# A change to a kernel

A Trainium2 kernel in raw Bass. Each change is traced through the code before it is run; then its result is given, and at the end why.

## The inputs

From the reference program:

~~~python
D_MODEL = 1024
BATCH = 1
SEQ = 256
DEPTH = 1
D_MIX = D_MODEL
N_MIXERS = 4
GROUP_W = D_MIX // N_MIXERS
CONF_KERNEL = 31
CONF_GROUPS = 4
GN_EPS = 1e-5
SCONV_KERNEL = 3
ATT_HEADS = 4
HEAD_DIM = GROUP_W // ATT_HEADS
MOBA_BLOCK = 256
MOBA_TOP_K = 3
Q_BLOCK = 128
LRU_BLOCKS = 4
LRU_BLOCK_W = GROUP_W // LRU_BLOCKS
LRU_CONV = 4
LRU_C = 8.0
D_FF = 4 * D_MODEL
RMS_EPS = 1e-6
CONF_COLS = 2 * GROUP_W
SC_COLS = 3 * GROUP_W
ATT_COLS = 3 * GROUP_W
LRU_COLS = 2 * GROUP_W
IN_COLS = CONF_COLS + SC_COLS + ATT_COLS + LRU_COLS
DEPTH_2 = 2
N_META = 16
N_A_LAYERS = DEPTH_2 // 2
N_B_LAYERS = DEPTH_2 - N_A_LAYERS
POOL_WINDOWS = (2, 4, 8, 16)
POOL_GROUP = D_MODEL // len(POOL_WINDOWS)
SB_HEADS = 16
SB_HEAD_DIM = D_MODEL // SB_HEADS
PEER_HEADS = 8
PEER_N_KEYS = 128
PEER_N_EXPERTS = PEER_N_KEYS * PEER_N_KEYS
PEER_TOPK = 16
PEER_QUERY_DIM = 256
PEER_HALF = PEER_QUERY_DIM // 2
PEER_CHUNK = 16
EPS = 1e-6
_drawn_inputs = setup_inputs
def setup_inputs(seed=0):
    out = dict(first_inputs(seed))
    for name, value in second_inputs(seed + 1).items():
        if name != "x":
            out[name + "_2"] = value
    return out
def setup_inputs(seed=0):
    import zlib
    import numpy as np
    out = dict(_drawn_inputs(seed))
    spreads = {}
    factors = {'conf_dw_b': 2.699,
     'conf_gn_b': 4.446,
     'lru_ba': 8.0,
     'lru_bx': 8.0,
     'norm_mix_2': 6.02,
     'norm_ffn_2': 3.685,
     'kv_norm_2': 6.039,
     'k_norm_2': 8.0,
     'q_norm_2': 8.0}
    for name, (base, spread) in spreads.items():
        noise = np.random.default_rng([zlib.crc32(name.encode()), seed]).standard_normal(out[name].shape)
        drawn = base * np.exp(spread * noise) if base else spread * noise
        out[name] = __import__('jax').numpy.asarray(drawn.astype(out[name].dtype))
    for name, factor in factors.items():
        out[name] = (out[name] * factor).astype(out[name].dtype)
    return out
~~~

## The kernel

This version passes the check below. Parts that the changes do not touch are left out, as marked.

~~~python
import math
from contextlib import ExitStack
import concourse.bass as bass
from concourse import mybir
F32, BF16 = mybir.dt.float32, mybir.dt.bfloat16
I32, U32 = mybir.dt.int32, mybir.dt.uint32
ALU = mybir.AluOpType
ACT = mybir.ActivationFunctionType
X = mybir.AxisListType.X
P = 128
BANK = 512
D = 1024
KD = D // P
T = 256
NT = T // P
META = 16
L = META + T
GW = 256
NC = GW // P
DFF = 4096
CHUNK = 512
FT = CHUNK // P
CONF_K, SC_K, LRU_K = 31, 3, 4
ATT_H, HD = 4, 64
LRU_C = 8.0
EPS, GN_EPS = 1e-6, 1e-5
PH, KEYS, TOPK = 8, 128, 16
EXPERTS = KEYS * KEYS
RING = 8
RING_W = 6
DEEP = 4
NEG = -1.0e30
MASKED = -3.0e38
POOL_GROUPS = 4
# ... lines 35 to 39 left out
V_CHAN = V_LAM + NC
G_PREMIX, G_PREMLP, G_MIX0, G_KV, G_MIX1 = (V_CHAN + KD * i for i in range(5))
# ... lines 42 to 44 left out
VECS = V_Q + 1
def program(nc, x, pre_mix_g, w_in, conf_dw_w, conf_dw_b, conf_gn_g, conf_gn_b, sconv_w, lru_conv_w,
# ... lines 47 to 50 left out
    with ctx:
# ... lines 52 to 54 left out
        def S(name):
            if name not in named:
                named[name] = nc.alloc_semaphore(name=name)
                count[name] = 0
            return named[name]
# ... lines 60 to 65 left out
        def step(engine, instruction, signals):
            instruction.then_inc(S(signals), 1)
            count[signals] += 1
            engine.wait_ge(S(signals), count[signals])
        W = 16912
        big = sb("big", [P, W + 16384])
        h = sb("residual", [P, 3, D])
        hn = sb("normed", [P, NT, D])
        ua = sb("ua", [P, 18 * 256])
        sc = sb("sc", [P, 17 * 256])
        gb = sb("gain_rows", [P, 2, D])
        vec = sb("vectors", [P, VECS])
        ident = sb("ident", [P, P])
# ... lines 79 to 81 left out
        half_col = sb("half", [P, 1])
        stats = sb("stats", [P, 12])
# ... lines 84 to 88 left out
        sel32 = sb("sel32", [P, 32])
        sel16 = sb("sel16", [P, META])
        head_sums = sb("head_sums", [P, 24])
        ratio = sb("ratio", [P, POOL_GROUPS, META])
        ratio_i = sb("ratio_i", [P, META], I32)
        work = sb("work", [P, 3, 256])
# ... lines 95 to 108 left out
        iota16 = sb("iota16", [P, TOPK])
        iota16_i = sb("iota16_i", [P, TOPK], I32)
        ps = ctx.enter_context(nc.psum_tensor("ps", [P, 8 * BANK], F32))
        def bank(b, n=1):
            return ps[:, BANK * b:BANK * (b + n)]
        def cut(ap, lo, a, b):
            return ap[:, lo:lo + a * b].rearrange("p (a b) -> p a b", a=a)
# ... lines 116 to 126 left out
        spad = cut(sc, 572, NC, SC_K - 1 + T)
        xpad = cut(sc, 1088, NC, LRU_K - 1 + T)
# ... lines 129 to 135 stand in the diff
        grows = gb[:, 1, P:2 * P]
        w1b = [cut(big, 4096, KD, CHUNK), cut(big, 8192, KD, CHUNK)]
        w2b = [cut(big, 12288, FT, D), cut(big, 0, FT, D)]
        h2t = cut(ua, 0, KD, T)
# ... lines 140 to 153 stand in the diff
        unseen, seen = big[:, 16512:16512 + L], big[:, 16784:16784 + P]
        ring_w = [big[:, W + D * i:W + D * (i + 1)] for i in range(RING_W)]
# ... lines 156 to 169 left out
        keys_t1 = cut(sc, 0, 2 * PH, KEYS)
        ring_at = [8320, 10368, 12416, 14464, 2048, 4096, 0]
# ... lines 172 to 213 stand in the diff
            return [(layer, t, g, half) for g in range(QUADS) for half in range(2)]
        UNITS = tile_units(0, 0) + [(0, NT, 0, 0)] + tile_units(0, 1) + tile_units(1, 0) + tile_units(1, 1)
        META_UNIT, L0_UNITS = 8, 17
# ... lines 217 to 236 left out
        def loaded(n):
            return S(f"pair{n % RING}_loaded{n // SPLIT}")
        def loads_of(n):
# ... lines 240 to 286 stand in the diff
                if t == NT:
                    for head in range(PH):
                        last = m.matmul(to[:, P * p:P * (p + 1)], q_meta[:, p, head, :], keys_t0[:, 2 * head + p, :],
                                        start=(head == 0), stop=(head == PH - 1))
                    continue
                at = first_column(t) + TOK * g
                for j in range(QUADS):
                    hp = 2 * (QUADS * half + j) + p
                    last = m.matmul(to[TOK * j:TOK * (j + 1), P * p:P * (p + 1)], qt[:, hp, at:at + TOK],
                                    keys_t0[:, hp, :], start=True, stop=True)
            last.then_inc(S("ffn0_scores_done"), 1)
        def scores0_act(act, n):
            act.wait_ge(S("ffn0_scores_done"), n + 1)
# ... lines 300 to 331 stand in the diff
                    scores0_pe(pe, 9 + (hp - 9) // 2, 3 * PH)
# ... lines 333 to 339 stand in the diff
                    scores0_act(act, 9 + (hp - 9) // 2)
            if 2 * PH <= hp < 2 * PH + QUADS:
# ... lines 342 to 344 left out
        def scores_ready(dve, u):
            if u < L0_UNITS:
                dve.wait_ge(S("ffn0_scores_out"), SCORE_ORDER.index(u) + 1)
            else:
                _, t, _, half = UNITS[u]
                dve.wait_ge(S("f_scores_out"), 2 * t + half + 1)
        def route(dve, u, stage):
# ... lines 352 to 363 left out
            if stage < 2:
                if stage == 0:
                    scores_ready(dve, u)
                part = slice(P * stage, P * (stage + 1))
# ... lines 368 to 405 left out
        def peer_gpsimd(pool):
            rows = peer_uv.rearrange("l e d -> (l e) d")
# ... lines 408 to 415 stand in the diff
                    slots_done(pool, "v_used", n - RING + 1)
                nc.gpsimd.indirect_dma_start(
                    out=pair_row(n), out_offset=None, in_=rows,
                    in_offset=bass.IndirectOffsetOnAxis(ap=expert[:, n // TOPK % DEEP, n % TOPK:n % TOPK + 1], axis=0))\
                    .then_inc(loaded(n), 16)
        def unit_rows(pe, u):
            _, t, g, _ = UNITS[u]
# ... lines 423 to 427 left out
            for k in range(KD):
                to = bank(2 + k // 4)[:, P * (k % 4):P * (k % 4 + 1)]
# ... lines 430 to 442 left out
                pe.wait_ge(S("tile_out"), group - 1)
# ... lines 444 to 475 left out
        def slot_weight(act, n):
# ... lines 477 to 479 left out
            same, to = (sel16 if tokens == META else sel32)[:], placed[:, n % RING, 0:tokens]
# ... lines 481 to 488 left out
        def add_group(dve, u):
            v = nc.vector
            _, t, g, _ = UNITS[u]
            tokens, group = unit_tokens(u), group_of(u)
            slots_done(dve, "v_used", TOPK * (u + 1))
            for par in range(2):
                for half in range(2):
                    r = 2 * TOK * par + TOK * half
                    to = h[TOK * g:TOK * g + tokens, t, BANK * half:BANK * (half + 1)]
                    last = v.tensor_tensor(to, to, bank(group % 2)[r:r + tokens, :], ALU.add)
                dve.drain()
            last.then_inc(S("tile_out"), 1)
        def peer_vector(dve):
# ... lines 502 to 507 stand in the diff
            units = len(UNITS)
            for s in range(units):
                for j in range(4):
# ... lines 511 to 514 left out
                    if j == 1 and s >= 1 and closes_group(s - 1):
# ... lines 516 to 521 stand in the diff
                                      hnt[:, :, 0:META].unsqueeze(2).broadcast_to([P, KD, PH, META]))\
# ... lines 523 to 528 left out
        def peer_scalar(act):
            units = len(UNITS)
            gates_exp(act, 0)
            for s in range(units):
                for j in range(4):
                    x = 4 * s + j
                    for q in range(4):
                        slot_weight(act, 4 * x + q)
                        if q == 1:
                            late_queries_act(act, x)
                            for t in range(NT):
                                attend_act(act, t, x - ATTEND[t])
                        if q == 3:
                            for t in range(NT):
                                attend_y_act(act, t, x - ATTEND[t])
                        if (j, q) == (3, 0) and s + 1 < units:
                            gates_exp(act, s + 1)
# ... lines 546 to 563 left out
        CHUNKS = 48
# ... lines 565 to 575 left out
        def product(pe, t, chunk, k, src, b, meta_bank=None):
# ... lines 577 to 750 left out
                act.wait_ge(S("tile_out"), 5 if t == 0 else 9)
# ... lines 752 to 864 left out
        def attend_dve(dve, t, i):
# ... lines 866 to 941 left out
            if late == 6:
                product_done(dve, t, C_O)
# ... lines 944 to 950 stand in the diff
                     "f_normed")
        with nc.Block(no_gpsimd_drain=True) as block:
            @block.sync
            def _(sp):
                sp.dma_start(h[:, 0:NT, :], x[0].rearrange("(t p) d -> p t d", p=P)).then_inc(S("x_loaded"), 16)
                rows = [(conf_dw_w[0], CONF_K), (sconv_w[0], SC_K), (lru_conv_w[0], LRU_K), (conf_dw_b, 1),
# ... lines 957 to 1199 left out
            def _(pe):
# ... lines 1201 to 1260 left out
                for head in range(ATT_H):
                    pe.wait_ge(S("att_probs_t_out"), head + 1)
                    r, c = HD * (head % 2), head // 2
                    to = bank(6)[r:r + HD, T * c:T * (c + 1)]
# ... lines 1265 to 1270 left out
                for t, ks in ((0, (2, 3, 0, 1)), (1, (2, 3, 0, 1)), (0, (4, 5, 6, 7)), (1, (4, 5, 6, 7))):
                    for k in ks:
                        for first, signal in ((2, "y_b"), (0, "y_a"), (4, "y_c"), (6, "y_d")):
                            if k == first and t == 0:
                                pe.wait_ge(S(signal), 1)
# ... lines 1276 to 1280 left out
                for t in range(NT):
                    pe.wait_ge(S("x1_normed"), t + 1)
                    for k in range(KD):
                        last = m.transpose(bank(4 + 2 * t + k // 4)[:, P * (k % 4):P * (k % 4 + 1)],
# ... lines 1285 to 1297 stand in the diff
                        sp.dma_start(w1b[b], w1_v[:, :, bass.ds(i * (2 * CHUNK) + CHUNK * (b + 2), CHUNK)])\
                            .then_inc(S(f"w1_{b}_loaded"), 16)
                        sp.wait_ge(S("down_done"), i * (2 * FT) + FT * (b + 2))
# ... lines 1301 to 1309 stand in the diff
                        act.wait_ge(S("up_done"), i * (2 * FT) + (q + 1))
                        a.activation(relu[:, q % 2, :], bank(4 + q % FT)[:, 0:T], ACT.Relu)\
                            .then_inc(S("up_bank_free"), 1)
                        act.drain()
                        act.wait_ge(S("down_done"), i * (2 * FT) + (q + 1))
                        a.activation(act2[:, q % FT, :], relu[:, q % 2, :], ACT.Square).then_inc(S("hidden_ready"), 1)
                        act.drain()
                act.wait_ge(S("mlp_done"), 1)
                for t in range(NT):
# ... lines 1319 to 1324 stand in the diff
                def seed(b, start):
                    return m.matmul(cut(bank(b), 0, 4, P), zeros[:], zeros[:].unsqueeze(1).broadcast_to([P, 4, P]),
# ... lines 1327 to 1329 left out
                last.then_inc(S("down_done"), FT)
                pe.wait_ge(S("h2_t"), 4)
                with pe.Fori(0, DFF // CHUNK // 2) as i:
                    def up(q):
                        b = q // FT
                        if q % FT == 0:
                            pe.wait_ge(S(f"w1_{b}_loaded"), i * 16 + 16)
                        pe.wait_ge(S("up_bank_free"), i * (2 * FT) + (q + 1))
# ... lines 1338 to 1341 left out
                    def down(q):
                        b = q // FT
                        if q % FT == 0:
                            pe.wait_ge(S(f"w2_{b}_loaded"), i * 16 + 16)
                        pe.wait_ge(S("hidden_ready"), i * (2 * FT) + (q + 1))
# ... lines 1347 to 1351 left out
                        last.then_inc(S("down_done"), 1)
# ... lines 1353 to 1355 left out
                            up(q + 1)
                        down(q)
# ... lines 1358 to 1481 stand in the diff
        "lru_conv_b", "lru_wa", "lru_ba", "lru_wx", "lru_bx", "lru_lam", "w_out", "post_mix_g", "pre_mlp_g", "mlp_w1",
        "mlp_w2", "post_mlp_g", "meta_tokens_2", "norm_mix_2", "norm_ffn_2", "pool_w_2", "pool_scale_2", "kv_norm_2",
# ... lines 1484 to 1503 left out
~~~

## The check

Each version is built for the chip and then run in the instruction-level simulator with its race detector on. The run must end, and the outputs must be finite and agree with the reference within bounds. A version can fail by a data race, a semaphore race, a deadlock, NaN or inf, wrong values, a read of memory that it has not written, or a refusal by the build. The simulator fills memory that was never written with NaN and refuses most reads of bytes that still belong to an earlier tile.

## Change 1, to the kernel above

~~~diff
--- before.py
+++ after.py
@@ -129,7 +129,7 @@
         conv = cut(sc, 1606, NC, T)
         ht = cut(sc, 2118, KD, T)
         yt = hn[:, :, :].rearrange("p t (a n) -> p (t a) n", n=T)
-        tmp_m = sc[0:META, 2048:3072]
+        tmp_m = sc[0:META, 0:D]
         tmp = sc[:, 0:2048].rearrange("p (t n) -> p t n", t=NT)
         lam = [lam_s[:, NC * i:NC * (i + 1)] for i in range(6)]
         vrows = gb[:, 1, 0:P]
@@ -140,14 +140,17 @@
         relu = cut(sc, 0, 2, T)
         act2 = cut(sc, 512, 4, T)
         KV0 = META + P
-        PADL = META + L
         keys_t0 = gb[:, :, :].rearrange("p a (j n) -> p (a j) n", n=KEYS)
-        q_meta = big[:, 0:2048].rearrange("p (w h n) -> p w h n", w=2, h=PH)
-        seq = [cut(big, PADL * KD * i, KD, PADL) for i in range(3)]
+        q_meta = sc[:, 2304:4352].rearrange("p (w h n) -> p w h n", w=2, h=PH)
         hnt = cut(big, 6144, KD, L)
         pooled = cut(big, 7168, KD, L)
-        hnm = big[0:META, 9600:9600 + D]
-        poolw = cut(big, 10624, 2 * POOL_GROUPS, GW)
+        poolw = cut(big, 4096, 2 * POOL_GROUPS, GW)
+        scale_row, ffn0_row = big[:, 12288:13312], big[:, 13312:14336]
+        ffn0_rows = big[:, 9344:10368]
+        query_rows = [big[:, 2048:3072], big[:, 3072:4096]]
+        band, before = cut(ua, 2048, POOL_GROUPS, P), cut(ua, 2560, POOL_GROUPS, META)
+        meta_before, meta_band = (cut(ua[0:META], 2624 + 64 * i, POOL_GROUPS, META) for i in range(2))
+        hnm = ua[0:META, 2752:2752 + D]
         qt = cut(ua, 0, 2 * PH, L)
         scores = cut(sc, 0, 2 * PH + 1, 256)
         wq_peer = cut(big, W, KD, 2 * D)
@@ -172,42 +175,41 @@
         early_slot, late_slot = hn[:, :, :].rearrange("p t d -> p (t d)"), big[:, W + 14336:W + 16384]
         X_TILES = [(P, t, META + P * t) for t in range(NT)]
         META_TILE = (META, NT, 0)
-        def normed(t, tag="ffn0"):
-            return hnm if t == NT else hn[:, t, :]
+        FFN0_TILES = [X_TILES[0], META_TILE, X_TILES[1]]
+        def normed(t):
+            return hnm if t == NT else (ffn0_rows, hn[:, 1, :])[t]
         def tile_banks(t):
             return bank(4, 2)[0:META] if t == NT else bank(2 * t, 2)
-        def act_squares(act, tiles, after, tag):
-            for n, (rows, t, _) in enumerate(tiles):
-                if after:
-                    act.wait_ge(S(after), n + 1)
-                step(act, nc.scalar.activation(ua[0:rows, 0:D], h[0:rows, t, :], ACT.Square,
-                                               accum_out=stats[0:rows, t:t + 1]), tag + "_squares")
-                act_root_mean(act, rows, t, tag)
+        def act_squares(act, rows, t, tag, scratch):
+            step(act, nc.scalar.activation(scratch[0:rows], h[0:rows, t, :], ACT.Square,
+                                           accum_out=stats[0:rows, t:t + 1]), tag + "_squares")
+            act_root_mean(act, rows, t, tag)
         def act_root_mean(act, rows, t, tag):
             step(act, nc.scalar.activation(stats[0:rows, 6 + t:7 + t], stats[0:rows, t:t + 1], ACT.Sqrt, scale=1.0 / D,
                                            bias=eps_col[0:rows]), tag + "_std")
         def dve_inverse_rms(dve, n, rows, t, tag):
             dve.wait_ge(S(tag + "_std"), n + 1)
             step(dve, nc.vector.reciprocal(stats[0:rows, 9 + t:10 + t], stats[0:rows, 6 + t:7 + t]), tag + "_inverse")
-        def transposed_bank(t, tag):
-            return 2 * t
-        def pe_transposes(pe, tiles, tag, before=0):
-            for n, (rows, t, _) in enumerate(tiles, before):
-                pe.wait_ge(S(tag + "_normed"), n + 1)
-                for k in range(KD):
-                    b = transposed_bank(t, tag)
-                    to = bank(b)[:, META * k:META * (k + 1)] if t == NT else \
-                        bank(b + k // 4)[:, P * (k % 4):P * (k % 4 + 1)]
-                    last = nc.tensor.transpose(to, normed(t, tag)[0:rows, P * k:P * (k + 1)], ident[0:rows, 0:rows])
-                last.then_inc(S(tag + "_t"), 1)
-        def transposed(tiles, tag="ffn"):
-            for n, (rows, t, at) in enumerate(tiles):
-                b = transposed_bank(t, tag)
-                if t == NT:
-                    yield n, cut(bank(b), 0, KD, META), 0, KD, at, META
-                else:
-                    for j in range(2):
-                        yield n, cut(bank(b + j), 0, 4, P), 4 * j, 4, at, P
+        FFN0_BANK = (0, 4, 2)
+        def ffn0_transposes(pe, n):
+            rows, t, _ = FFN0_TILES[n]
+            b = FFN0_BANK[t]
+            pe.wait_ge(S("ffn0_normed"), n + 1)
+            for k in range(KD):
+                to = bank(b)[:, META * k:META * (k + 1)] if t == NT else \
+                    bank(b + k // 4)[:, P * (k % 4):P * (k % 4 + 1)]
+                last = nc.tensor.transpose(to, normed(t)[0:rows, P * k:P * (k + 1)], ident[0:rows, 0:rows])
+            last.then_inc(S("ffn0_t"), 1)
+        def ffn0_transposes_out(dve, n):
+            _, t, at = FFN0_TILES[n]
+            b = FFN0_BANK[t]
+            dve.wait_ge(S("ffn0_t"), n + 1)
+            if t == NT:
+                nc.vector.tensor_copy(hnt[:, :, 0:META], cut(bank(b), 0, KD, META)).then_inc(S("ffn0_t_out"), 1)
+                return
+            for j in range(2):
+                nc.vector.tensor_copy(hnt[:, 4 * j:4 * j + 4, at:at + P], cut(bank(b + j), 0, 4, P))\
+                    .then_inc(S("ffn0_t_out"), 1)
         QUADS = 4
         TOK = P // QUADS
         def tile_units(layer, t):
@@ -240,47 +242,70 @@
             return 16 * (n % SPLIT // RING + 1)
         rows_x = bank(2, 2)
         meta_spread = cut(ua, 0, KD, P)
-        LAYER0_TILES = [X_TILES[0], META_TILE]
-        def peer_norm_dve(dve, last_rows):
-            v = nc.vector
-            def norm(n, rows, t):
-                dve_inverse_rms(dve, n, rows, t, "ffn0")
-                step(dve, v.scalar_tensor_tensor(normed(t)[0:rows], h[0:rows, t, :], stats[0:rows, 9 + t:10 + t],
-                                                 gb[0:rows, 1, :], ALU.mult, ALU.mult), "ffn0_normed")
-            dve.wait_ge(S("gain1_loaded"), 32)
-            for n, (rows, t, _) in enumerate(LAYER0_TILES):
-                norm(n, rows, t)
-            for n, psum, k, blocks, at, cols in transposed(LAYER0_TILES):
-                dve.wait_ge(S("ffn0_t"), n + 1)
-                v.tensor_copy(hnt[:, k:k + blocks, at:at + cols], psum).then_inc(S("ffn0_t_out"), 1)
-            last_rows()
-            norm(2, P, 1)
-            for _, psum, k, blocks, at, cols in transposed(X_TILES[1:]):
-                dve.wait_ge(S("ffn0_t"), 3)
-                v.tensor_copy(hnt[:, k:k + blocks, at:at + cols], psum).then_inc(S("ffn0_t_out"), 1)
+        def ffn0_norm(dve, n):
+            rows, t, _ = FFN0_TILES[n]
+            dve_inverse_rms(dve, n, rows, t, "ffn0")
+            step(dve, nc.vector.scalar_tensor_tensor(normed(t)[0:rows], h[0:rows, t, :], stats[0:rows, 9 + t:10 + t],
+                                                     ffn0_row[0:rows], ALU.mult, ALU.mult), "ffn0_normed")
         SCORE_ORDER = [0, 1, 2, 3, 4, 5, 6, 7, META_UNIT, 9, 11, 13, 15, 10, 12, 14, 16]
+        def query_rows_pe(pe, half):
+            if half:
+                pe.wait_ge(S("ffn0_scores_out"), 1)
+            for b in range(2):
+                at = D * half + BANK * b
+                for k in range(KD):
+                    last = nc.tensor.matmul(bank(6 + b), hnt[:, k, META:META + P], wq_peer[:, k, at:at + BANK],
+                                            start=(k == 0), stop=(k == KD - 1))
+                last.then_inc(S("q_rows_done"), 1)
+        def query_rows_act(act, half):
+            for b in range(2):
+                act.wait_ge(S("q_rows_done"), 2 * half + b + 1)
+                nc.scalar.activation(query_rows[half][:, BANK * b:BANK * (b + 1)], bank(6 + b), ACT.Copy)\
+                    .then_inc(S("q_rows"), 1)
+        def query_columns_pe(pe, half):
+            if half:
+                pe.wait_ge(S("q0_out"), 2)
+            for b in range(2):
+                pe.wait_ge(S("q_rows"), 2 * half + b + 1)
+                for c in range(4):
+                    hp = 4 * b + c
+                    last = nc.tensor.transpose(bank(4 + b)[:, P * c:P * (c + 1)],
+                                               query_rows[half][:, P * hp:P * (hp + 1)], ident[:])
+                last.then_inc(S("q0_t"), 1)
+        def query_columns_to(half, b):
+            return qt[:, PH * half + 4 * b:PH * half + 4 * b + 4, META:META + P], cut(bank(4 + b), 0, 4, P)
+        def query_columns_act(act, half, b):
+            act.wait_ge(S("q0_t"), 2 * half + b + 1)
+            to, psum = query_columns_to(half, b)
+            nc.scalar.activation(to, psum, ACT.Copy).then_inc(S("q0_out"), 1)
+        def query_columns_dve(dve, half, b):
+            dve.wait_ge(S("q0_t"), 2 * half + b + 1)
+            to, psum = query_columns_to(half, b)
+            nc.vector.tensor_copy(to, psum).then_inc(S("q0_out"), 1)
+        def late_query(t, hp):
+            return (hp, 0, META) if t == NT else (2 * PH + hp, META + P, P)
         def queries0_pe(pe, t, hp):
-            n = 2 * PH * t + hp
-            at, cols = (0, META + P) if t == 0 else (META + P, P)
+            n, at, cols = late_query(t, hp)
             if n >= 2:
                 pe.wait_ge(S("ffn0_q_out"), n - 1)
             for k in range(KD):
-                last = nc.tensor.matmul(bank(4 + hp % 2)[:, 0:cols], wq_peer[:, k, P * hp:P * (hp + 1)],
+                last = nc.tensor.matmul(bank(4 + n % 2)[:, 0:cols], wq_peer[:, k, P * hp:P * (hp + 1)],
                                         hnt[:, k, at:at + cols], start=(k == 0), stop=(k == KD - 1))
             last.then_inc(S("ffn0_q_done"), 1)
         def queries0_act(act, t, hp):
-            a = nc.scalar
-            at, cols = (0, META + P) if t == 0 else (META + P, P)
-            act.wait_ge(S("ffn0_q_done"), 2 * PH * t + hp + 1)
-            if t == 0:
-                a.activation(q_meta[:, hp % 2, hp // 2, META * (hp // 2):META * (hp // 2 + 1)],
-                             bank(4 + hp % 2)[:, 0:META], ACT.Copy)
-            a.activation(qt[:, hp, at:at + cols], bank(4 + hp % 2)[:, 0:cols], ACT.Copy).then_inc(S("ffn0_q_out"), 1)
-        def scores0_pe(pe, n, q_ready):
+            n, at, cols = late_query(t, hp)
+            act.wait_ge(S("ffn0_q_done"), n + 1)
+            head = hp // 2
+            to = q_meta[:, hp % 2, head, META * head:META * (head + 1)] if t == NT else qt[:, hp, at:at + cols]
+            nc.scalar.activation(to, bank(4 + n % 2)[:, 0:cols], ACT.Copy).then_inc(S("ffn0_q_out"), 1)
+        def scores0_pe(pe, n, q_ready=0):
             m = nc.tensor
             _, t, g, half = UNITS[SCORE_ORDER[n]]
             to = bank(6 + n % 2)
-            pe.wait_ge(S("ffn0_q_out"), q_ready)
+            if n < META_UNIT:
+                pe.wait_ge(S("q0_out"), 2 * half + 2)
+            else:
+                pe.wait_ge(S("ffn0_q_out"), q_ready)
             if n >= 2:
                 pe.wait_ge(S("ffn0_scores_out"), n - 1)
             for p in range(2):
@@ -300,32 +325,47 @@
             nc.scalar.activation(scores[:, SCORE_ORDER[n], :], bank(6 + n % 2)[:, 0:256], ACT.Copy)\
                 .then_inc(S("ffn0_scores_out"), 1)
         def peer_head_pe(pe):
-            pe_transposes(pe, LAYER0_TILES, "ffn0")
+            ffn0_transposes(pe, 0)
+            pe.wait_ge(S("ffn0_t_out"), 2)
+            pe.wait_ge(S("peer_wq0_loaded"), 16)
+            query_rows_pe(pe, 0)
+            ffn0_transposes(pe, 1)
+            query_columns_pe(pe, 0)
+            pe.wait_ge(S("keys0_loaded"), 16)
+            scores0_pe(pe, 0)
+            query_rows_pe(pe, 1)
+            query_columns_pe(pe, 1)
+            scores0_pe(pe, 1)
             pe.wait_ge(S("ffn0_t_out"), 3)
-            pe.wait_ge(S("peer_wq0_loaded"), 16)
-            for hp in range(2 * PH):
-                queries0_pe(pe, 0, hp)
-                if hp == 1:
-                    pe_transposes(pe, X_TILES[1:], "ffn0", 2)
-                if hp == 8:
-                    pe.wait_ge(S("keys0_loaded"), 16)
-                    scores0_pe(pe, 0, PH)
-            scores0_pe(pe, 1, 2 * PH)
-            pe.wait_ge(S("ffn0_t_out"), 5)
             unit_rows(pe, 0)
-            for n in range(2, 9):
-                scores0_pe(pe, n, 2 * PH)
+            for n in range(2, META_UNIT):
+                scores0_pe(pe, n)
+            ffn0_transposes(pe, 2)
         def peer_head_act(act):
-            act.wait_ge(S("q_meta_zeroed"), 1)
-            for hp in range(2 * PH):
-                queries0_act(act, 0, hp)
-                if hp == 8:
-                    scores0_act(act, 0)
-            for n in range(1, 9):
+            for n in range(2):
+                act.wait_ge(S("h1"), n + 1)
+                act_squares(act, *FFN0_TILES[n][0:2], "ffn0", ua[:, 0:D])
+            query_rows_act(act, 0)
+            query_columns_act(act, 0, 0)
+            scores0_act(act, 0)
+            act.wait_ge(S("h1"), 3)
+            act_squares(act, *FFN0_TILES[2][0:2], "ffn0", sc[:, 1024:2048])
+            query_rows_act(act, 1)
+            for b in range(2):
+                query_columns_act(act, 1, b)
+            for n in range(1, META_UNIT):
                 scores0_act(act, n)
-        LATE_QUERIES = 4
+        LATE_META, LATE_QUERIES = 2, 6
         def late_queries_pe(pe, x):
+            if LATE_META <= x < LATE_META + 4:
+                if x == LATE_META:
+                    pe.wait_ge(S("ffn0_t_out"), 5)
+                    pe.wait_ge(S("q_meta_zeroed"), 1)
+                for i in range(4):
+                    queries0_pe(pe, NT, 4 * (x - LATE_META) + i)
             hp = x - LATE_QUERIES
+            if hp == 0:
+                scores0_pe(pe, META_UNIT, 2 * PH)
             if 0 <= hp < 2 * PH:
                 queries0_pe(pe, 1, hp)
                 if hp in (9, 11, 13, 15):
@@ -333,7 +373,14 @@
             if 2 * PH <= hp < 2 * PH + QUADS:
                 scores0_pe(pe, 13 + hp - 2 * PH, 4 * PH)
         def late_queries_act(act, x):
+            if LATE_META <= x < LATE_META + 4:
+                if x == LATE_META:
+                    act.wait_ge(S("q_meta_zeroed"), 1)
+                for i in range(4):
+                    queries0_act(act, NT, 4 * (x - LATE_META) + i)
             hp = x - LATE_QUERIES
+            if hp == 0:
+                scores0_act(act, META_UNIT)
             if 0 <= hp < 2 * PH:
                 queries0_act(act, 1, hp)
                 if hp in (9, 11, 13, 15):
@@ -408,8 +455,10 @@
             for n in range(SLOTS):
                 if n % TOPK == 0:
                     pool.wait_ge(S("experts_ready"), n // TOPK + 1)
-                if n == 6:
-                    pool.wait_ge(S("ffn0_scores_done"), META_UNIT + 1)
+                if n == 4:
+                    pool.wait_ge(S("q0_t"), 4)
+                if n == RING - 1:
+                    pool.wait_ge(S("ffn0_t"), 3)
                 if n == SLOT_MOVES + RING - 1:
                     pool.wait_ge(S("ffn0_q_done"), 4 * PH)
                 if n >= RING:
@@ -502,6 +551,7 @@
             v = nc.vector
             for stage in range(4):
                 route(dve, 0, stage)
+            ffn0_norm(dve, 2)
             for stage in range(2):
                 route(dve, 1, stage)
             gates_of(dve, 0)
@@ -516,6 +566,8 @@
                         add_group(dve, s - 1)
                     if not ahead:
                         routes_at(dve, s, j)
+                    if (s, j) == (0, 1):
+                        ffn0_transposes_out(dve, 2)
                     if (s, j) == (PH - 2, 3):
                         dve.wait_ge(S("ffn0_scores_done"), L0_UNITS)
                         v.tensor_copy(meta_spread.rearrange("p k (h t) -> p k h t", h=PH),
@@ -944,7 +996,7 @@
                 step(dve, v.tensor_tensor(h[:, t, :], h[:, t, :], bank(6, 2), ALU.add), "f_h3")
             if late == 7:
                 if t == 0:
-                    dve.wait_ge(S("gain0_loaded"), 48)
+                    dve.wait_ge(S("gain0_loaded"), 32)
                 dve_inverse_rms(dve, t, P, t, "f")
                 dve.wait_ge(S("a_kt"), ONE["a_kt"] * t + 3 - t)
                 step(dve, v.scalar_tensor_tensor(rows_n, h[:, t, :], stats[:, 9 + t:10 + t], gb[:, 0, :], ALU.mult, ALU.mult),
@@ -1285,13 +1337,13 @@
                                            hn[:, t, P * k:P * (k + 1)], ident[:])
                     last.then_inc(S("x1_t"), 1)
         forget({"gain0_loaded", "gain1_loaded", "meta_loaded", "w1_0_loaded", "w1_1_loaded", "w2_0_loaded", "h2_t", "dve_order"})
-        with nc.Block(no_gpsimd_drain=True) as block:
+        TILES = [X_TILES[0], META_TILE, X_TILES[1]]
+        with nc.Block() as block:
             @block.sync
             def _(sp):
                 w1_v = mlp_w1[0].rearrange("(k p) n -> p k n", p=P)
                 w2_v = mlp_w2[0].rearrange("(f p) n -> p f n", p=P)
                 sp.dma_start(w2b[1], w2_v[:, FT:2 * FT, :]).then_inc(S("w2_1_loaded"), 16)
-                sp.dma_start(gb[:, 0, :], pool_scale[0].partition_broadcast(P)).then_inc(S("gain0_loaded"), 16)
                 with sp.Fori(0, DFF // CHUNK // 2 - 1) as i:
                     for b in range(2):
                         sp.wait_ge(S("up_done"), i * (2 * FT) + FT * (b + 1))
@@ -1301,9 +1353,65 @@
                         sp.dma_start(w2b[b], w2_v[:, bass.ds(i * (2 * FT) + FT * (b + 2), FT), :])\
                             .then_inc(S(f"w2_{b}_loaded"), 16)
                 sp.dma_start(wq_peer, peer_wq[0].rearrange("(k p) n -> p k n", p=P)).then_inc(S("peer_wq0_loaded"), 16)
+                sp.wait_ge(S("up_done"), DFF // P - FT)
+                sp.dma_start(poolw, pool_w[0].rearrange("g (k p) n -> p (g k) n", p=P)).then_inc(S("pool_w_loaded"), 16)
+                sp.wait_ge(S("down_done"), DFF // P)
+                sp.dma_start(scale_row, pool_scale[0].partition_broadcast(P)).then_inc(S("scale_loaded"), 16)
+                sp.dma_start(ffn0_row, norm_ffn[0].partition_broadcast(P)).then_inc(S("ffn0_gain_loaded"), 16)
+                sp.wait_ge(S("x2"), NT)
+                sp.dma_start(gb[:, :, :].rearrange("p a n -> p (a n)"), peer_keys[0]).then_inc(S("keys0_loaded"), 16)
+                sp.wait_ge(S("ffn0_scores_done"), L0_UNITS)
+                sp.dma_start(gb[:, 0, :], norm_ffn[1].partition_broadcast(P)).then_inc(S("gain0_loaded"), 16)
+                kv_v, p_v = w_kv.rearrange("(k p) n -> k p n", p=P), peer_wq[1].rearrange("(k p) n -> k p n", p=P)
+                q_v, o_v = (w[0].rearrange("(k p) n -> k p n", p=P) for w in (w_q, w_o))
+                for c in range(NT * CHUNKS):
+                    n, k = c % CHUNKS // KD, c % KD
+                    if c == RING_W:
+                        sp.wait_ge(S("experts_ready"), 9)
+                        sp.dma_start(sc[:, 0:2 * PH * KEYS], peer_keys[1]).then_inc(S("keys1_loaded"), 16)
+                    if c >= RING_W:
+                        sp.wait_ge(S("w_used"), c - RING_W + 1)
+                    src = (q_v[k], kv_v[k, :, 0:D], kv_v[k, :, D:2 * D], o_v[k], p_v[k, :, 0:D], p_v[k, :, D:2 * D])[n]
+                    sp.dma_start(ring_w[c % RING_W], src).then_inc(S(f"w{c % RING_W}_loaded"), 16)
+                out_v = out[0].rearrange("(t p) d -> p t d", p=P)
+                for t in range(NT):
+                    for g in range(QUADS):
+                        r = slice(TOK * g, TOK * (g + 1))
+                        sp.wait_ge(S("tile_out"), 9 + QUADS * t + g + 1)
+                        sp.dma_start(out_v[r, t, :], h[r, t, :]).then_inc(S("out_stored"), 16)
+                sp.wait_ge(S("out_stored"), 16 * NT * QUADS)
+            @block.gpsimd
+            def _(pool):
+                g = nc.gpsimd
+                def band_step(instruction):
+                    step(pool, instruction, "bands_ready")
+                for i in range(POOL_GROUPS):
+                    w = 2 ** (i + 1)
+                    for to, cols in ((band, P), (before, META), (meta_before, META), (meta_band, META)):
+                        band_step(g.memset(to[:, i, :], 1.0 / w))
+                    for to, cols, base in ((band, P, 0), (meta_band, META, 0)):
+                        band_step(g.affine_select(out=to[:, i, :], in_=to[:, i, :], compare_op=ALU.is_ge, fill=0.0, base=0,
+                                                  pattern=[[1, cols]], channel_multiplier=-1))
+                    for to, cols, apart in ((band, P, 0), (before, META, P), (meta_before, META, META), (meta_band, META, 0)):
+                        band_step(g.affine_select(out=to[:, i, :], in_=to[:, i, :], compare_op=ALU.is_ge, fill=0.0,
+                                                  base=w - 1 - apart, pattern=[[-1, cols]], channel_multiplier=1))
+                    band_step(g.affine_select(out=band[:, i, :], in_=band[:, i, :], compare_op=ALU.not_equal,
+                                              fill=1.0 / w - 1.0, base=0, pattern=[[-1, P]], channel_multiplier=1))
+                step(pool, g.memset(unseen, 0.0), "masks_ready")
+                step(pool, g.affine_select(out=unseen[:, L - P:], in_=unseen[:, L - P:], compare_op=ALU.is_gt, fill=1.0,
+                                           base=0, pattern=[[-1, P]], channel_multiplier=1), "masks_ready")
+                step(pool, g.memset(seen, 1.0), "masks_ready")
+                step(pool, g.affine_select(out=seen, in_=seen, compare_op=ALU.is_gt, fill=0.0,
+                                           base=0, pattern=[[-1, P]], channel_multiplier=1), "masks_ready")
+                step(pool, g.memset(half_col[:], 0.5), "masks_ready")
+                pool.wait_ge(S("m_squares"), NT)
+                g.memset(q_meta, 0.0).then_inc(S("q_meta_zeroed"), 1)
+                peer_gpsimd(pool)
             @block.scalar
             def _(act):
                 a = nc.scalar
+                act.wait_ge(S("meta_loaded"), 16)
+                act_squares(act, META, NT, "pool", sc[:, 3072:3072 + D])
                 act.sem_inc(S("up_bank_free"), FT)
                 with act.Fori(0, DFF // CHUNK // 2) as i:
                     for q in range(2 * FT):
@@ -1319,6 +1427,75 @@
                     step(act, a.activation(sc[:, 3072:3072 + D], bank(2 * t, 2), ACT.Square, accum_out=stats[:, t:t + 1]),
                          "m_squares")
                     act_root_mean(act, P, t, "m")
+                for t in range(NT):
+                    act.wait_ge(S("x2"), t + 1)
+                    act_squares(act, P, t, "pool", ua[:, 0:D])
+                peer_head_act(act)
+                peer_scalar(act)
+            @block.vector
+            def _(dve):
+                v = nc.vector
+                step(dve, v.tensor_copy(iota16[:], iota16_i[:]), "dve_order")
+                for sel, n in ((sel32, 32), (sel16, META)):
+                    step(dve, v.tensor_reduce(sel[:], ident[:].rearrange("p (j t) -> p t j", t=n), X, ALU.add),
+                         "dve_order")
+                step(dve, v.tensor_copy(ratio[:, 0, :], ratio_i[:]), "dve_order")
+                step(dve, v.reciprocal(ratio[:, 3, :], ratio[:, 0, :]), "dve_order")
+                for g in range(POOL_GROUPS):
+                    step(dve, v.tensor_scalar(ratio[:, g, :], ratio[:, 3, :], 2.0 ** (g + 1), 1.0, ALU.mult, ALU.max),
+                         "ratio_ready")
+                dve.wait_ge(S("bands_ready"), 11 * POOL_GROUPS)
+                step(dve, v.tensor_tensor(meta_band, meta_band, ratio[0:META], ALU.mult), "dve_order")
+                step(dve, v.tensor_tensor(meta_band, meta_band,
+                                          ident[0:META, 0:META].unsqueeze(1).broadcast_to([META, POOL_GROUPS, META]),
+                                          ALU.subtract), "meta_band_ready")
+                def pool_norm(n, rows, t, to):
+                    dve_inverse_rms(dve, n, rows, t, "pool")
+                    step(dve, v.tensor_scalar(to, h[0:rows, t, :], stats[0:rows, 9 + t:10 + t], None, ALU.mult), "pool_normed")
+                def scaled(t):
+                    dve_inverse_rms(dve, t, P, t, "m")
+                    step(dve, v.scalar_tensor_tensor(tmp[:, t, :], bank(2 * t, 2), stats[:, 9 + t:10 + t], gb[:, 1, :],
+                                                     ALU.mult, ALU.mult), "dve_order")
+                def added(t):
+                    step(dve, v.tensor_tensor(h[:, t, :], h[:, t, :], tmp[:, t, :], ALU.add), "x2")
+                def pooled_out(n, signal):
+                    _, t, at = TILES[n]
+                    dve.wait_ge(S("pool_done"), signal)
+                    j, blocks, cols = (0, KD, META) if t == NT else ((signal - 1) % 3, 4, P)
+                    psum = cut(bank(4), 0, KD, META) if t == NT else cut(bank(6 + j), 0, 4, P)
+                    gain = vec[:, G_MIX0 + 4 * j:G_MIX0 + 4 * j + blocks].unsqueeze(2).broadcast_to([P, blocks, cols])
+                    v.tensor_tensor(pooled[:, 4 * j:4 * j + blocks, at:at + cols], psum, gain, ALU.mult)\
+                        .then_inc(S("pooled"), 1)
+                def add_mixed(n):
+                    rows, t, _ = TILES[n]
+                    dve.wait_ge(S("mixed"), n + 1)
+                    to = tmp_m if t == NT else tmp[:, t, :]
+                    step(dve, v.tensor_tensor(to, tile_banks(t), scale_row[0:rows], ALU.mult), "dve_order")
+                    step(dve, v.tensor_tensor(h[0:rows, t, :], h[0:rows, t, :], to, ALU.add), "h1")
+                pool_norm(0, META, NT, hnm)
+                dve.wait_ge(S("gain1_loaded"), 16)
+                scaled(0)
+                added(0)
+                scaled(1)
+                pool_norm(1, P, 0, hn[:, 0, :])
+                added(1)
+                pooled_out(0, 1)
+                pool_norm(2, P, 1, hn[:, 1, :])
+                pooled_out(0, 2)
+                dve.wait_ge(S("scale_loaded"), 16)
+                add_mixed(0)
+                pooled_out(1, 3)
+                pooled_out(2, 4)
+                pooled_out(2, 5)
+                dve.wait_ge(S("ffn0_gain_loaded"), 16)
+                ffn0_norm(dve, 0)
+                ffn0_transposes_out(dve, 0)
+                add_mixed(1)
+                add_mixed(2)
+                ffn0_norm(dve, 1)
+                ffn0_transposes_out(dve, 1)
+                query_columns_dve(dve, 0, 1)
+                peer_vector(dve)
             @block.tensor
             def _(pe):
                 m = nc.tensor
@@ -1358,124 +1535,39 @@
                 for b in range(4):
                     last = seed(b, False)
                 last.then_inc(S("mlp_done"), 1)
-            @block.vector
-            def _(dve):
-                v = nc.vector
-                step(dve, v.tensor_copy(iota16[:], iota16_i[:]), "dve_order")
-                for sel, n in ((sel32, 32), (sel16, META)):
-                    step(dve, v.tensor_reduce(sel[:], ident[:].rearrange("p (j t) -> p t j", t=n), X, ALU.add),
-                         "dve_order")
-                step(dve, v.tensor_copy(ratio[:, 0, :], ratio_i[:]), "dve_order")
-                step(dve, v.reciprocal(ratio[:, 3, :], ratio[:, 0, :]), "dve_order")
-                for g in range(POOL_GROUPS):
-                    step(dve, v.tensor_scalar(ratio[:, g, :], ratio[:, 3, :], 2.0 ** (g + 1), 1.0, ALU.mult, ALU.max),
-                         "ratio_ready")
-                dve.wait_ge(S("gain1_loaded"), 16)
-                for t in range(NT):
-                    dve_inverse_rms(dve, t, P, t, "m")
-                    step(dve, v.scalar_tensor_tensor(tmp[:, t, :], bank(2 * t, 2), stats[:, 9 + t:10 + t], gb[:, 1, :],
-                                                     ALU.mult, ALU.mult), "dve_order")
-                    step(dve, v.tensor_tensor(h[:, t, :], h[:, t, :], tmp[:, t, :], ALU.add), "x2")
-        TILES = [X_TILES[0], META_TILE, X_TILES[1]]
-        with nc.Block() as block:
-            @block.sync
-            def _(sp):
-                sp.dma_start(gb[:, 1, :], norm_ffn[0].partition_broadcast(P)).then_inc(S("gain1_loaded"), 16)
-                sp.dma_start(poolw, pool_w[0].rearrange("g (k p) n -> p (g k) n", p=P)).then_inc(S("pool_w_loaded"), 16)
-                sp.wait_ge(S("ffn0_normed"), 3)
-                sp.dma_start(gb[:, :, :].rearrange("p a n -> p (a n)"), peer_keys[0]).then_inc(S("keys0_loaded"), 16)
-                sp.wait_ge(S("ffn0_scores_done"), L0_UNITS)
-                sp.dma_start(gb[:, 0, :], norm_ffn[1].partition_broadcast(P)).then_inc(S("gain0_loaded"), 16)
-                kv_v, p_v = w_kv.rearrange("(k p) n -> k p n", p=P), peer_wq[1].rearrange("(k p) n -> k p n", p=P)
-                q_v, o_v = (w[0].rearrange("(k p) n -> k p n", p=P) for w in (w_q, w_o))
-                for c in range(NT * CHUNKS):
-                    n, k = c % CHUNKS // KD, c % KD
-                    if c == RING_W:
-                        sp.wait_ge(S("experts_ready"), 9)
-                        sp.dma_start(sc[:, 0:2 * PH * KEYS], peer_keys[1]).then_inc(S("keys1_loaded"), 16)
-                    if c >= RING_W:
-                        sp.wait_ge(S("w_used"), c - RING_W + 1)
-                    src = (q_v[k], kv_v[k, :, 0:D], kv_v[k, :, D:2 * D], o_v[k], p_v[k, :, 0:D], p_v[k, :, D:2 * D])[n]
-                    sp.dma_start(ring_w[c % RING_W], src).then_inc(S(f"w{c % RING_W}_loaded"), 16)
-                out_v = out[0].rearrange("(t p) d -> p t d", p=P)
-                for t in range(NT):
-                    for g in range(QUADS):
-                        r = slice(TOK * g, TOK * (g + 1))
-                        sp.wait_ge(S("tile_out"), 9 + QUADS * t + g + 1)
-                        sp.dma_start(out_v[r, t, :], h[r, t, :]).then_inc(S("out_stored"), 16)
-                sp.wait_ge(S("out_stored"), 16 * NT * QUADS)
-            @block.gpsimd
-            def _(pool):
-                for i in range(3):
-                    nc.gpsimd.memset(seq[i][:, :, 0:META], 0.0).then_inc(S("pads_ready"), 1)
-                pool.wait_ge(S("pooled"), 2 * POOL_GROUPS)
-                nc.gpsimd.memset(q_meta, 0.0).then_inc(S("q_meta_zeroed"), 1)
-                g = nc.gpsimd
-                step(pool, g.memset(unseen, 0.0), "masks_ready")
-                step(pool, g.affine_select(out=unseen[:, L - P:], in_=unseen[:, L - P:], compare_op=ALU.is_gt, fill=1.0,
-                                           base=0, pattern=[[-1, P]], channel_multiplier=1), "masks_ready")
-                step(pool, g.memset(seen, 1.0), "masks_ready")
-                step(pool, g.affine_select(out=seen, in_=seen, compare_op=ALU.is_gt, fill=0.0,
-                                           base=0, pattern=[[-1, P]], channel_multiplier=1), "masks_ready")
-                step(pool, g.memset(half_col[:], 0.5), "masks_ready")
-                peer_gpsimd(pool)
-            @block.scalar
-            def _(act):
-                act.wait_ge(S("meta_loaded"), 16)
-                act_squares(act, TILES, None, "pool")
-                act_squares(act, TILES, "h1", "ffn0")
-                peer_head_act(act)
-                peer_scalar(act)
-            @block.vector
-            def _(dve):
-                v = nc.vector
-                for n, (rows, t, _) in enumerate(TILES):
-                    dve_inverse_rms(dve, n, rows, t, "pool")
-                    step(dve, v.tensor_scalar(normed(t)[0:rows], h[0:rows, t, :], stats[0:rows, 9 + t:10 + t], None,
-                                              ALU.mult), "pool_normed")
-                dve.wait_ge(S("pads_ready"), 3)
-                for n, psum, k, blocks, at, cols in transposed(TILES):
-                    dve.wait_ge(S("pool_t"), n + 1)
-                    gain = vec[:, G_MIX0 + k:G_MIX0 + k + blocks].unsqueeze(2).broadcast_to([P, blocks, cols])
-                    step(dve, v.tensor_tensor(seq[0][:, k:k + blocks, META + at:META + at + cols], psum, gain,
-                                              ALU.mult), "pool_t_out")
-                sums = [seq[0], seq[1], seq[2], seq[1], seq[2]]
-                for g in range(POOL_GROUPS):
-                    src, to, w, k = sums[g], sums[g + 1], 2 ** g, 2 * g
-                    step(dve, v.tensor_tensor(to[:, k:KD, META:PADL], src[:, k:KD, META:PADL],
-                                              src[:, k:KD, META - w:PADL - w], ALU.add), "dve_order")
-                    r = ratio[:, g, :].unsqueeze(1).broadcast_to([P, 2, META])
-                    part = work[:, 0, 0:2 * META].rearrange("p (a n) -> p a n", a=2)
-                    body = to[:, k:k + 2, :]
-                    step(dve, v.tensor_tensor(part, body[:, :, META:2 * META], r, ALU.mult), "dve_order")
-                    for lo, n, s in ((0, META, part), (META, T, body[:, :, 2 * META:])):
-                        step(dve, v.scalar_tensor_tensor(pooled[:, k:k + 2, lo:lo + n], s, 0.5 ** (g + 1),
-                                                         seq[0][:, k:k + 2, META + lo:META + lo + n],
-                                                         ALU.mult, ALU.subtract), "pooled")
-                dve.wait_ge(S("gain0_loaded"), 32)
-                def add_mixed(n):
-                    rows, t, _ = TILES[n]
-                    dve.wait_ge(S("mixed"), n + 1)
-                    to = tmp_m if t == NT else tmp[:, t, :]
-                    step(dve, v.tensor_tensor(to, tile_banks(t), gb[0:rows, 0, :], ALU.mult), "dve_order")
-                    step(dve, v.tensor_tensor(h[0:rows, t, :], h[0:rows, t, :], to, ALU.add), "h1")
-                add_mixed(0)
-                add_mixed(1)
-                peer_norm_dve(dve, lambda: add_mixed(2))
-                peer_vector(dve)
-            @block.tensor
-            def _(pe):
-                m = nc.tensor
-                pe_transposes(pe, TILES, "pool")
-                pe.wait_ge(S("pool_t_out"), 5)
-                pe.wait_ge(S("pool_w_loaded"), 16)
-                for n, (rows, t, at) in enumerate(TILES):
+                def pool_sums(n):
+                    _, t, _ = TILES[n]
+                    earlier, apart = (hnm, meta_before) if t == 0 else (hn[:, 0, :], before)
+                    for k in range(KD):
+                        cols = slice(P * k, P * (k + 1))
+                        if t == NT:
+                            last = m.matmul(bank(4)[:, META * k:META * (k + 1)], hnm[:, cols], meta_band[:, k // 2, :],
+                                            start=True, stop=True)
+                            continue
+                        to = bank(6 + k // 4)[:, P * (k % 4):P * (k % 4 + 1)]
+                        m.matmul(to, hn[:, t, cols], band[:, k // 2, :], start=True, stop=False)
+                        last = m.matmul(to[:, 0:META], earlier[:, cols], apart[:, k // 2, :], start=False, stop=True)
+                        if k == 3:
+                            last.then_inc(S("pool_done"), 1)
+                    last.then_inc(S("pool_done"), 1)
+                def pool_products(n, ready):
+                    rows, t, at = TILES[n]
                     for g in range(POOL_GROUPS):
-                        pe.wait_ge(S("pooled"), 2 * POOL_GROUPS if n else 2 * (g + 1))
+                        pe.wait_ge(S("pooled"), ready[g // 2])
                         for k in range(2):
                             last = m.matmul(tile_banks(t)[:, GW * g:GW * (g + 1)], pooled[:, 2 * g + k, at:at + rows],
                                             poolw[:, 2 * g + k, :], start=(k == 0), stop=(k == 1))
                     last.then_inc(S("mixed"), 1)
+                pe.wait_ge(S("meta_band_ready"), 1)
+                pe.wait_ge(S("pool_normed"), 2)
+                pool_sums(0)
+                pe.wait_ge(S("pool_w_loaded"), 16)
+                pool_products(0, (1, 2))
+                pool_sums(1)
+                pe.wait_ge(S("pool_normed"), 3)
+                pool_sums(2)
+                pool_products(1, (3, 3))
+                pool_products(2, (4, 5))
                 peer_head_pe(pe)
                 peer_tensor(pe)
 _INS = ["x", "pre_mix_g", "w_in", "conf_dw_w", "conf_dw_b", "conf_gn_g", "conf_gn_b", "sconv_w", "lru_conv_w",
~~~

### Trace

1. The hunks, in diff order.
 - `tmp_m` moves to sc 0:1024.
 - `seq` goes and `q_meta` moves to sc 2304:4352. `poolw` moves to big 4096:6144. `scale_row` is big 12288:13312, `ffn0_row` 13312:14336, `ffn0_rows` 9344:10368 and `query_rows` 2048:4096. The bands and `hnm` lie in ua 2048:3776.
 - `act_squares` works per tile; ffn0 transposes use `FFN0_BANK = (0, 4, 2)`.
 - Tile 0 queries become row products (banks 6, 7) plus transposes (banks 4, 5). Meta queries move to x = 2..5.
 - Gather guards: n = 4 waits `q0_t`, n = 7 waits `ffn0_t`; the n = 6 guard goes.
 - `ffn0_norm(dve, 2)` enters `peer_vector` after `route(dve, 0, ·)`; its copy-out comes at (0, 1). The `gain0_loaded` wait is 32.
 - The MLP block and the peer block merge; pooling becomes matmuls with signals `pool_done`, `pooled`, `mixed`.

2. Are the weight buffers free when the new DMAs land? `poolw` overlays `w1b[0]` (4096:8192). The wait is `up_done` 32 - 4 = 28, which is chunks 0..6, and chunk 6 is the last on `w1b[0]`. `scale_row` and `ffn0_row` overlay `w2b[0]`; `down_done` starts at FT = 4, so 32 means 28 downs, again chunks 0..6. Both counts are right.

3. `gb`: the keys DMA waits `x2` at 2, after both `scaled` reads of `gb[:, 1, :]`. `gain0_loaded` loses its pool_scale increment, so 48 becomes 32, in agreement.

4. Bands: each group makes 4 + 2 + 4 + 1 = 11 steps, 44 in all, matching `11 * POOL_GROUPS`. `band` keeps 0 <= t-p <= w-1 at 1/w and has 1/w - 1 on the diagonal. `before` keeps p >= 128 + t - w + 1. `meta_band` is multiplied by max(w/(t+1), 1), then loses the identity. These give mean minus x, with the gain applied in `pooled_out`, so the values agree with the removed sums.

5. Accumulation in PSUM: `band` opens 128 columns, then the second matmul adds into columns 0:16 with `start=False`. The next k opens its group after the previous closed. The Trainium skill's PSUM page says a first matmul clears bits for the bank but not data, so closed sums survive.

6. Banks in pooling. `pool_sums(2)` rewrites 6, 7 after `pool_products(0, (1, 2))` waited `pooled` 2. `pool_products(1, (3, 3))` writes bank 4 after its read-out at `pooled` 3. Signals 1, 2, 3, 4, 5 give j = 0, 1, meta, 0, 1. Products into banks 0, 1 follow `pool_normed` 2, which follows `scaled(1)`. In order.

7. `hnt` (6144:8320) overlaps `pooled` (7168:9344). Can tile 0's copy-out hit pooled columns still being read? It waits `ffn0_t` 1, and that transpose is queued on PE after `pool_products(2, ...)`. The skill's TensorE page states that matmuls complete in program order, so the overlap closes.

8. Does the head deadlock? Vector does norm 0, copy-out 0, `add_mixed(1)`, `add_mixed(2)`, norm 1, copy-out 1, columns (0, 1). PE does transposes 0, row products, transposes 1, columns 0, scores 0. ACT has `ffn0_std` 2 after `h1` 2. `q0_out` 2 needs ACT's (0, 0) and Vector's (0, 1), both available. `ffn0_norm(2)` needs `ffn0_std` 3, which ACT gives after `scores0_act(0)`. No cycle.

9. Banks in the head. META transposes use `FFN0_BANK[2]` = 2, freed by `add_mixed(2)` before `ffn0_normed` 2. Tile 1 uses 4, 5, not the rows in 2, 3, after `q0_out` 4 waited in the half-1 scores. `query_rows_pe(1)` waits `ffn0_scores_out` 1 for bank 6, and `q_rows` 2 came earlier for bank 7. These close.

10. ua and sc. `qt` covers ua 0:4352, over `hnm` and the bands; its half-1 rows are written after PE has read `hnm` in transposes 1. The third squares scratch sc 1024:2048 waits `h1` 3, after `tmp`. `q_meta` is zeroed after `m_squares` 2; score units 9..16 overwrite it only after the meta score in PE order. Closed.

11. Late queries: `ffn0_t_out` reaches 2 + 1 + 2 = 5 at (0, 1), before x = 2. Meta queries fill n = 0..15, tile 1 n = 16..31, in line with `4 * PH`. The last scores come at x = 25, ahead of x = 27, where (6, 3) waits for 17.

12. The gather slots. `ring_at = [8320, 10368, 12416, 14464, 2048, 4096, 0]`; the removed n = 6 guard covered old `q_meta` at 0, and the new n = 4 guard covers `query_rows` at 2048, so index n selects the entry, 2048 wide. Slot 0 is 8320:10368, over `ffn0_rows`, already transposed. Slot 1 ends at 12416, over 128 columns of `scale_row`, already read by `add_mixed(2)`. Slot 5 covers `poolw`, already used. Slot 7 is `hn`, guarded by `ffn0_t` 3.

13. Slot 2 is 12416:14464 and contains all of `ffn0_row` (13312:14336). Who reads that last? `ffn0_norm(dve, 2)`, reading `ffn0_row[0:rows]`, runs after the four stages of `route(dve, 0, stage)`. What holds gather n = 2? Only `pool.wait_ge(S("experts_ready"), 1)` at n = 0; the guards stand at n = 4 and n = 7, and `n >= RING` does not apply.

14. Where `experts_ready` is incremented is in left-out lines. Its name and the `expert[...]` operand tie it to the four route stages, all of which precede the norm on Vector; `gates_of(dve, 0)` is separate and later. If it fires in a route stage, Pool may issue n = 0, 1, 2 while Vector is at the norm. The DMA write of 13312:14336 and Vector's read are then unordered. Gathers 0 and 1 delay the third in time, but that delay is no wait.

15. Weighing: counts, values, banks and waits elsewhere agree. The one open place is gather n = 2 into slot 2 against the tile 1 norm's read of `ffn0_row`. A late signal in the unseen lines would close it; the printed order makes that the less likely reading. The forecast is a data race on big 13312:14336.

Verdict before the run: it fails with a data race (chance of passing: 36 in 100).

### Result

The version failed with a data race.

~~~text
RaceCondition: Single-core race (core 0)
WRITE(big) without proper synchronization with prior op READ(big) which is DVE instruction #225, but this WRITE is only synchronized with DVE instructions through #223. The current op is SDMA packets on SWDGE queue 0 (qPoolDynamic) engines 0,1,2,3,4,5,6,7,8,9,10,11,12,13,14,15 (#2 on engine 0).
Prior Instruction I-6799 : DVE TensorScalarPtr wait:S[ffn0_inverse]>=3 out=[dt.float32@normed_set+1024:[[2048, 128], [1, 1024]]] in=[dt.float32@residual_set+1024:[[3072, 128], [1, 1024]], dt.float32@stats_set+10:[[12, 128], [1, 1]], dt.float32@big_set+13312:[[33296, 128], [1, 1024]]] op0=AluOpType.mult reverse0=False op1=AluOpType.mult reverse1=False apply_transpose=False is_tensor_scalar_addr=False is_scalar_tensor_tensor=True is_tensor_tensor_scan=False negate_second_output=False  update:S[ffn0_normed]++1
Current Instruction I-1276 :  PL DMACopy out=[dt.float32@big_set+12416:[[33296, 128], [1, 2048]]] in=[dt.float32@in_peer_uv_2_set:[[2048, 32768], [1, 2048]], dt.uint32@expert_set+2:[[64, 128], [1, 1]], R[Pool_last_index_1274]] queue=qPoolDynamic mode=Copy oob_is_err=True cce_op=AluOpType.bypass single_packet=False ant_dge_precooked=False  update:S[pair2_loaded0]+=16
~~~

## Trying a fix

Steps 13 to 15 found this fault. The write is the gather into big+12416, 2048 wide, with index `expert`+2, so n = 2. DVE #225 reads big+13312 in `ffn0_norm(dve, 2)`. Pool is ordered only through #223. The repair is to order gather 2 after `ffn0_normed` 3, leaving gathers 0 and 1 free.

~~~diff
--- before.py
+++ after.py
@@ -456,4 +456,6 @@
                 if n % TOPK == 0:
                     pool.wait_ge(S("experts_ready"), n // TOPK + 1)
+                if n == 2:
+                    pool.wait_ge(S("ffn0_normed"), 3)
                 if n == 4:
                     pool.wait_ge(S("q0_t"), 4)
~~~

`ffn0_normed` gets one increment per norm, and the third belongs to the racing read, so the wait at n = 2 covers it. The norm needs `ffn0_std` 3 from ACT, which needs no gather, so no deadlock arises. The other slots' last readers appear covered by the existing waits. What remains is a second fault, hidden behind this early race, in the later queries or left-out lines. Chance of passing: 83 in 100.

The patched version passed the check.

The run confirms that the wait at n = 2 orders gather 2 after the tile 1 norm, and no second fault appeared in the simulator; the patched version was not run on a chip. It cures the fault and keeps every move of the change. It gives up the overlap of gather 2, and of those queued behind it, with that norm. Running the norm ahead of `route(dve, 0, stage)` would likely serve too.

## Why change 1 failed

The rule comes from the code: a DMA write into bytes that another engine still reads needs a wait that includes that read, and a wait for earlier work on the same engine does not include it. Before the change the gain lay in `gb[:, 1, :]`, outside the ring, and the third norm came before `peer_vector`.

By the code, a chip has no order here either: the gather could replace the gain during the read, giving wrong values whenever it lands early (not run).

The trace in hindsight. The forecast was right. Step 13 decided it, with step 14 for the order on Vector. Recounted, and they hold: 44 band steps, `down_done` 32 meaning 28 downs, `ffn0_t_out` 5, last scores at x = 25. Step 14 rested on left-out lines for the place of `experts_ready`; the message settles that it does not cover the norm. Step 12 inferred the slot layout from the printed list `ring_at`, whose use in `pair_row` is left out; the message confirms slot 2 only. Step 4 takes the `ratio_i` contents from unseen lines. The pass of the patched version supports the other closures for the simulator only.

To carry over. When a buffer moves into memory that a gather ring reuses, and its last read moves after the work that releases the gathers, find the slot that covers it and check that a wait at or before that slot's first gather includes that read.
